# A change to a kernel

A Trainium2 kernel in raw Bass. Each change is traced through the code before it is run; then its result is given, and at the end why.

## The inputs

From the reference program:

~~~python
D_MODEL = 1024
BATCH = 1
SEQ = 256
DEPTH = 2
HEAD_DIM = 64
NA_HEADS = 8
GQA_Q_HEADS = 8
GQA_KV_HEADS = 2
GRID_W = 64
NA_WIN_ROWS = 8
NA_WIN_COLS = 16
SWA_WINDOW = 128
SWA_BLOCK = 128
ROPE_THETA = 10000.0
PEER_HEADS = 8
PEER_N_KEYS = 128
PEER_N_EXPERTS = PEER_N_KEYS * PEER_N_KEYS
PEER_TOPK = 16
PEER_KEY_DIM = 256
PEER_CHUNK = 128
N_BRANCH = 2
EPS = 1e-6
NA_WIDTH = NA_HEADS * HEAD_DIM
GQA_Q_WIDTH = GQA_Q_HEADS * HEAD_DIM
GQA_KV_WIDTH = GQA_KV_HEADS * HEAD_DIM
IN_SPLITS = (NA_WIDTH, 2 * NA_WIDTH, 3 * NA_WIDTH,
             3 * NA_WIDTH + GQA_Q_WIDTH,
             3 * NA_WIDTH + GQA_Q_WIDTH + GQA_KV_WIDTH,
             3 * NA_WIDTH + GQA_Q_WIDTH + 2 * GQA_KV_WIDTH)
IN_COLS = IN_SPLITS[-1] + N_BRANCH * D_MODEL
CTX_LEN = 256
D_MIX = D_MODEL
W_ATTN = D_MIX // 4
W_FOURIER = D_MIX // 4
W_CONV = D_MIX // 4
W_POOL = D_MIX // 4
N_Q_HEADS = W_ATTN // HEAD_DIM
N_KV_HEADS = 2
Q_PER_KV = N_Q_HEADS // N_KV_HEADS
N_FOURIER_HEADS = 4
def setup_inputs(seed=0):
    out = dict(first_inputs(seed))
    for name, value in second_inputs(seed + 1).items():
        if name != "x":
            out[name + "_2"] = value
    return out
def setup_inputs(seed=0):
    import zlib
    import numpy as np
    out = dict(_drawn_inputs(seed))
    spreads = {}
    factors = {'norm_mix': 6.101,
     'gate_bias': 8.0,
     'qk_norm': 7.759,
     'na_rpb': 3.153,
     'swa_sink': 8.0,
     'norm_ffn': 5.435,
     'g_norm1_2': 5.109,
     'g_norm2_2': 10.591,
     'q_norm_g_2': 8.0,
     'k_norm_g_2': 8.0,
     'conv_dw_b_2': 55.588,
     'conv_ln_g_2': 64.0,
     'conv_ln_b_2': 64.0,
     'pool_scale_2': 7.326}
    for name, (base, spread) in spreads.items():
        noise = np.random.default_rng([zlib.crc32(name.encode()), seed]).standard_normal(out[name].shape)
        drawn = base * np.exp(spread * noise) if base else spread * noise
        out[name] = __import__('jax').numpy.asarray(drawn.astype(out[name].dtype))
    for name, factor in factors.items():
        out[name] = (out[name] * factor).astype(out[name].dtype)
    return out
~~~

## The kernel

This version passes the check below. Parts that the changes do not touch are left out, as marked.

~~~python
import math
from contextlib import ExitStack
import numpy as np
import concourse.bass as bass
from concourse import mybir
FP32 = mybir.dt.float32
U32 = mybir.dt.uint32
ALU = mybir.AluOpType
ACT = mybir.ActivationFunctionType
AX = mybir.AxisListType
P = 128
D = 1024
KD = D // P
T = 256
TT = T // P
DEPTH = 2
EPS = 1e-6
HD = 64
NA_HEADS = 8
GQA_HEADS = 8
GRID_W = 64
GRID_H = T // GRID_W
WIN_ROWS, WIN_COLS = 8, 16
SWA_WINDOW = 128
THETA = 10000.0
KEYS = 128
TOPK = 16
PEER_HEADS = 8
HALVES = 2 * PEER_HEADS
CONV = 31
CONV_PAD = CONV // 2
POOL_WINDOWS = (2, 4, 8, 16)
D_FF = 2816
KF = D_FF // P
N_MOD = 6 * KD
# ... lines 36 to 42 stand in the diff
TM_WIDE = WIDE
MOD_PAD = P // WIDE
MOD_ROUNDS = N_MOD // (WIDE * WIDE)
MOD_STEPS = MOD_ROUNDS * KD
MOD_FIRST, MOD_NORM = (0, 3), (3, 3)
MOD_UNITS = [[u for u in range(N_GATE) if l == 0 or u not in (4, 8, 12)] for l in range(DEPTH)]
MOD_TURN, MOD_MERGE, MOD_QUERY = 1, 1, 3
MOD_AHEAD = 2
GQA_ORDER = [h for pair in zip(range(4), range(4, 8)) for h in pair]
ATT2_ORDER = [0, 2, 1, 3]
def columns(parts):
    at, out = 0, {}
    for name, n in parts:
        out[name] = (at, n)
        at += n
    return out, at
C1, C1_N = columns([
    ("ones_d", P), ("head_mean", P), ("rot1", P), ("ident", P), ("iota16", TOPK), ("eps", 1), ("cond", 2 * KD)]
    + [(f"{n}{l}", w) for l in range(DEPTH) for n, w in (
        ("b_mod", N_MOD), ("g_mix", KD), ("g_ffn", KD), ("g_qk", 4), ("gate_bias", N_GATE), ("sink", GQA_HEADS),
        ("sub_keys", 2 * KEYS))]
    + [("cos1", 2 * T), ("sin1", 2 * T), ("swa_mask", 2 * T), ("na_mask", 2 * T)])
C1_FIXED = C1["cos1"][0]
C2, C2_N = columns([(f"{n}{l}", w) for l in range(DEPTH) for n, w in (
    ("g1", KD), ("g2", KD), ("g_q", 1), ("g_k", 1), ("dw_w", 2 * CONV), ("dw_b", 2),
    ("ln_g", 2), ("ln_b", 2), ("pool_scale", 2))] + [
    ("ones_c", P), ("dft_d", 2 * P), ("dft_n", 2 * TT * T), ("pool", len(POOL_WINDOWS) * TT * T),
    ("rot2", P), ("cos2", 2 * T), ("sin2", 2 * T)])
C2_VECTORS = C2["ones_c"][0]
C2_CONTEXT = C2["rot2"][0]
TILES_MIX1 = N_MOD * KD + (N_QK1 + N_V1 + N_GATE) * KD + 2 * KD * 4 + KD * KD + HALVES * KD
TILES_MIX2 = (N_FM2 + TM_WIDE) * KD + 4 + 2 + 4 + KD * KD
TILES_FFN2 = 2 * KF * KD + KD * KF
TILES_CONTEXT = (TILES_MIX2, TILES_FFN2 + 2 * KD)
TILES_L2 = (N_FM2 + TM_WIDE) * KD + 4 + 4 + 2 + KD * KD + 2 * KF * KD + KD * KF
def blocks(tiles):
    return -(-tiles // BT)
ENDS = [sum(blocks(TILES_MIX1 + TILES_CONTEXT[m]) for m in range(l + 1)) for l in range(DEPTH)]
N_BLOCKS = -(-sum(blocks(TILES_MIX1 + TILES_CONTEXT[l]) + blocks(TILES_L2) for l in range(DEPTH)) // RING) * RING
# ... lines 82 to 88 stand in the diff
Y_AT = 4
UP_AT = 8
SIDE_AT = 2
DIAGS = 8
CONTEXT_AT = (8, 4)
FFN_AT, FFO_AT = 18, 84
def beside(l, n):
    q, last = divmod(n, GROUP)
    beat = q - CONTEXT_AT[1]
    if l == 0 or last != GROUP - 1 or q % TILE_GROUPS < 2 * Y_AT:
        return False
    return FFO_AT <= beat < FFO_AT + 2 * KD or FFN_AT <= beat < FFO_AT and q % 2 == 1
def last_beside(l, t):
    return max(n for n in range(t * SLOTS, (t + 1) * SLOTS) if beside(l, n))
ON_PE = [[n for n in range(PICKS) if not beside(l, n)] for l in range(DEPTH)]
PLACE = [{n: p for p, n in enumerate(ON_PE[l])} for l in range(DEPTH)]
CONTEXT_FM = (5, 6, 7, 8, 0, 1, 2, 3, 4)
CONTEXT_UNITS = 8
TOKEN_FM = (5, 6, 7, 8, 0, 1, 2, 3, 4)
NORMS_AFTER = 8
TAPS_FIRST = 22
TAPS_BEFORE = {4: 3, 5: 4, 6: 4, 7: 4, 8: 3}
TAPS_THEN = 10
TAPS_LAST = 3
MIX_BEFORE = ("dft", "dft", "pool")
OUT_BESIDE = 4
OUT_BEFORE_PW, OUT_AFTER_PW = {("G1", 2): (2, 3), ("G0", 3): (6,), ("G1", 3): (7,)}, ((0, 1), (4, 5))
MIX_BETWEEN = {("G0", 0): ("dft",), ("G1", 0): ("pool",), ("G0", 1): ("mean",), ("G1", 1): ("four", "four"), ("G0", 2): ("var",),
               ("G1", 2): ("plin", "plin")}
PAIRS_AHEAD = 2
PROBS = 2 * (PAIRS_AHEAD + 1)
def context_items(l):
    beats = {}
    def put(beat, name, n=1):
        beats.setdefault(beat, []).extend([name] * n)
    if l == 0:
        put(2, "cnorm")
        for i in range(N_FM2):
            put(14 + 2 * i, "cfm")
        for j in range(3):
            put(27 + 2 * j, "chn")
        for t in range(TT):
            put(34 + 3 * t, "ctm")
        for u in range(CONTEXT_UNITS):
            put(38 + 3 * u, "cS")
            put(47 + 3 * u, "cT")
            put(51 + 3 * u, "cO")
        for beat, name in ((61, "cmean"), (64, "cdft"), (67, "cdft"), (70, "cpool"), (73, "cdft"), (74, "cpool"),
                           (77, "cfour"), (78, "cfour"), (79, "cplin"), (80, "cplin"), (81, "cvar"),
                           (89, "cpw"), (90, "cpw")):
            put(beat, name)
        for n in range(KD):
            put(94 + 2 * n, "cout")
    else:
        put(2, "cfnorm")
        for j in range(KF):
            put(FFN_AT + 3 * j, "cffn")
            put(FFN_AT + 3 * j + 1, "cffn")
        for n in range(KD):
            put(FFO_AT + 2 * n, "cffo")
        for beat, name in ((107, "cknorm"), (116, "ckey"), (117, "cval"), (120, "ckn")):
            put(beat, name)
    return beats
HEADS_FIRST = 4
LATE_PIECE = 3
def late_query(h):
    return (2 * KD * (h - HEADS_FIRST + 1) - 1) // LATE_PIECE
LATE_COPY = {late_query(h) + 1: h for h in range(HEADS_FIRST, PEER_HEADS)}
LATE_SCORE = {late_query(h) + 2: h for h in range(HEADS_FIRST, PEER_HEADS)}
LATE_END = max(LATE_SCORE)
# ... lines 159 to 165 stand in the diff
        nonlocal at
        table.setdefault(name, []).extend(range(at, at + n))
        at += n
    def attention(name, units, beside=None, layer=None):
        for kind, p in attention_order(units // 2)[PAIRS_AHEAD if beside else 0:]:
            if layer is not None:
                for between in MIX_BETWEEN.get((kind, p), ()):
                    add(f"{between}{layer}")
            if kind in "TO" or kind == "S" and beside:
                add(name + kind, 2)
            elif beside:
                add(beside)
    for l in range(DEPTH):
        for name, n in (("norm", 1), ("qk", 2), ("headnorm", 1), ("qk", 1), ("headnorm", 1), ("qk", 1), ("headnorm", 1),
                        ("qk", 1), ("headnorm", 1), ("qk", 1), ("headnorm", 1), ("attS", 2), ("qk", 1), ("headnorm", 2),
                        ("val", TT), ("attS", 2), ("rot", 2), ("val", 1), ("rot", 1)):
            add("att%dS" % l if name == "attS" else f"{name}{l}", n)
        attention(f"att{l}", N_GATE, f"gate{l}")
        add(f"branch{l}", 8)
        for name, n in (("out", 4), ("fnorm", 1)):
            add(f"{name}{l}", n)
        for name in QUERY_ORDER:
            add(f"{name}{l}")
        context = context_items(l)
        for q in range(GROUPS):
            if q in LATE_SCORE:
                add(f"score{l}")
            if q + 1 in LATE_COPY:
                add(f"query{l}")
            if q == ROWS_AT:
                add(f"rows{l}", 2)
            if q == TILE_GROUPS + UP_AT // GROUP:
                add(f"ytr{l}", 2)
            for name in context.get(q - CONTEXT_AT[l], ()):
                add(name)
        add(f"ytr{l}", 2)
    for l in range(DEPTH):
        for name, n in (("fm", 1), ("norm2_", 1), ("fm", NORMS_AFTER - 1), ("hn2_", 3), ("fm", N_FM2 - NORMS_AFTER),
                        ("tm", TT), ("rot2_", 2)):
            add(f"{name}{l}", n)
        for name in MIX_BEFORE:
            add(f"{name}{l}")
        attention(f"attx{l}", 8, layer=l)
        for name, n in (("pw", 2), ("out2_", KD - OUT_BESIDE), ("ffn", 1), ("fnorm2_", 1),
                        ("ffn", 2 * KF - 1), ("ffo", 8)):
            add(f"{name}{l}", n)
    return table
def attention_order(pairs):
    steps = [("S", p) for p in range(PAIRS_AHEAD)]
    for p in range(pairs):
        steps.append(("G0", p))
        steps.append(("T", p))
        if p + PAIRS_AHEAD < pairs:
            steps.append(("S", p + PAIRS_AHEAD))
        steps.append(("G1", p))
        steps.append(("O", p))
    return steps
ITEMS = item_table()
def program(nc, stream, consts1, consts2, x_in, ctx_in, na_bias, experts, out):
    ctx = ExitStack()
    with ctx:
        def sb(name, shape, dt=FP32):
            return ctx.enter_context(nc.sbuf_tensor(name, shape, dt))
        ring = sb("ring", [P, RING, BT, P])
        x1 = sb("x1", [P, KD, T])
        h1 = sb("h1", [P, KD, T])
        c1 = sb("c1", [P, C1_FIXED])
        lent = sb("lent", [P, C1_N - C1_FIXED])
        xc = sb("xc", [P, KD, T])
        key_c = sb("key_c", [P, DEPTH, T])
        val_c = sb("val_c", [P, DEPTH, TT, P])
        small = sb("small", [P, 4 * 512])
        mx = sb("mx", [P, PROBS, 2])
        neg_mx = sb("neg_mx", [P, PROBS, 2])
        total = sb("total", [P, PROBS, 2])
        sink_e = sb("sink_e", [P, PROBS, 2])
        arena = sb("arena", [P, ARENA])
        work = [ctx.enter_context(nc.psum_tensor(f"work{b}", [P, 512], FP32)) for b in range(4)]
        sc_t = sb("sc_t", [P, KD, MOD_PAD])
        mod_row = sb("mod_row", [P, 2, 512])
        mods = sb("mods", [P, DEPTH, N_MOD, 2])
        acc = ctx.enter_context(nc.psum_tensor("acc", [P, 2 * D], FP32))
        y_acc = [acc[:, t * D:(t + 1) * D] for t in range(TT)]
        tok = [acc[:, D:2 * D].rearrange("p (k t) -> p k t", t=P), h1[:, :, 0:P]]
        used = [0]
        def carve(*shape):
            n = math.prod(shape)
            view = arena[:, used[0]:used[0] + n]
            used[0] += n
            assert used[0] <= ARENA, used[0]
# ... lines 256 to 263 left out
        after_norms = used[0]
        used[0] = 0
        merged = carve(KD, T)
        mtmp = carve(2, 2 * T)
        used[0] = 14 * T
        gates = carve(N_GATE, T)
        o1 = carve(8, T)
        assert used[0] <= after_norms
        used[0] = after_norms
# ... lines 273 to 279 left out
        used[0] = 0
        rows = carve(ROWS, 2 * D)
        down, up = rows[:, :, 0:D], rows[:, :, D:2 * D]
        lent_at = used[0]
# ... lines 284 to 286 left out
        sv = carve(2, TOPK)
        si_f = carve(2, TOPK)
        si = carve(2, TOPK).bitcast(U32)
        cand = carve(TOPK, TOPK)
        cand_rest = carve(TOPK * TOPK)
        top = carve(TOPK)
        sel = carve(TOPK).bitcast(U32)
        place_i = carve(2, TOPK).bitcast(U32)
        place_f = carve(2 * TOPK)
        eq = carve(2 * TOPK, TOPK)
        key = carve(2 * TOPK)
        expert_f = carve(TOPK)
        expert = carve(PICKS).bitcast(U32)
        expd = carve(PICKS)
        ssum = carve(HEADS)
        gate = carve(PICKS)
        dot = carve(PICKS)
        gel = carve(PICKS)
        diag = carve(DIAGS, P)
        y_row = carve(D)
        rnorm_f = carve(T)
        y_side = y_row
        spare_at = used[0]
        gx_at = spare_at - T - D - DIAGS * P
        gx = arena[:, gx_at:gx_at + KD * T].rearrange("p (k t) -> p k t", t=T)
        sq_part = eq[:, :, :].rearrange("p a b -> p (a b)")
        def lend(view, at, *shape):
            view = view[:, at:at + math.prod(shape)]
            return view.rearrange("p (a b) -> p a b", b=shape[1]) if len(shape) == 2 else view
        mod_flat = mod_row[:, :, :].rearrange("p a b -> p (a b)")
        c2_c = arena[:, lent_at:lent_at + C2_CONTEXT]
        c2_v = arena[:, spare_at:spare_at + C2_VECTORS]
        h_c = lend(lent, 0, KD, T)
        mix_c = h_c
        raw_c = lend(small, 0, 3, T)
        ca_c = lend(small, 4 * T, 2, T)
        f_c = ca_c
        cv_c = lend(small, 6 * T, 2, T)
        ab_c = lend(small, 0, TT, 2 * T)
        csq_c = lend(small, 0, 2, T)
        cs_c = lend(small, 2 * T, 2, T)
        p_c = lend(mod_flat, 0, TT, 2 * P)
        sq_c = lend(mod_flat, 0, 3, T)
        yf_c = lend(mod_flat, 2 * T, 2, T)
        prob_t_c = [lend(arena, lent_at + C2_CONTEXT, T)]
        assert C2_CONTEXT + T <= HALVES * T
        used[0] = spare_at
        glu_c = carve(2, T + 2 * CONV_PAD)
        zp_c = lend(arena, spare_at, 2, T)
        prob_c = [yf_c[:, 0, :], yf_c[:, 1, :], carve(T)]
        prob_t_c.append(carve(T))
        rs_c = [lend(small, 3 * T, T), prob_c[2], prob_t_c[1]]
        gs1_c = carve(KD)
        gs2_c = carve(KD)
        gains_c = arena[:, used[0] - 2 * KD:used[0]]
        silu_c = lend(small, 6 * T, 2, T)
        key_raw_c = lend(mod_flat, 0, T)
        key_sq_c = lend(mod_flat, T, T)
        key_rs_c = lend(mod_flat, 2 * T, T)
        def hid_c(j):
            return arena[:, lent_at + j * T:lent_at + (j + 1) * T] if j < HALVES \
                else small[:, (j - HALVES) * T:(j - HALVES + 1) * T]
        used[0] = 0
        h2 = carve(KD, T)
        mix = carve(KD, T)
        gs1 = carve(KD)
        gs2 = carve(KD)
        rnorm2 = carve(T)
        silu_a = carve(2, T)
        glu = carve(2, T + 2 * CONV_PAD)
        raw2 = carve(2, T)
        key2 = carve(2 * T)
        sq2 = carve(3, T)
        rs2 = carve(3, T)
        rtmp2 = carve(2 * T)
        v2 = carve(2 * TT, P)
        p2 = carve(TT, 2 * P)
        f2 = carve(2, T)
        ca = carve(2, T)
        cv = carve(2, T)
# ... lines 367 to 376 stand in the diff
        hid = carve(KF, T)
        csq = lend(small, 6 * T, 2, T)
        ab = lend(small, 0, TT, 2 * T)
        zp = lend(small, 4 * T, 2, T)
        def k1(name, l=""):
            at, n = C1[f"{name}{l}"]
            return c1[:, at:at + n] if at < C1_FIXED else lent[:, at - C1_FIXED:at - C1_FIXED + n]
        def k2(name, l="", view=c2):
            at, n = C2[f"{name}{l}"]
            return view[:, at:at + n]
        sems = {}
        def sem(name):
            if name not in sems:
                sems[name] = ctx.enter_context(nc.semaphore(name))
            return sems[name]
        block_full = [sem(f"block_full{s}") for s in range(RING)]
        block_free = [sem(f"block_free{s}") for s in range(RING)]
        rows_full = [sem(f"rows_full{s}") for s in range(ROWS)]
        rows_free = [sem(f"rows_free{s}") for s in range(ROWS)]
        bank_full = sem("bank_full")
        bank_free = [sem(f"bank_free{b}") for b in range(4)]
        def copied(eng, name, j):
            m = ITEMS[name][j]
            eng.wait_ge(bank_free[m % 4], m // 4 + 1)
        class Steps:
            def __init__(self, eng, name):
                self.eng, self.own, self.n = eng, f"{name}_step", {}
            def step(self, ins, name=None, last=True):
                name = name or self.own
                self.n[name] = self.n.get(name, 0) + 1
                ins.then_inc(sem(name), 1)
                if last:
                    self.eng.wait_ge(sem(name), self.n[name])
            def need(self, name, n):
                self.eng.wait_ge(sem(name), n)
            def full(self, name, j=0):
                m = ITEMS[name][j]
                self.eng.wait_ge(bank_full, m + 1)
                return work[m % 4]
            def free(self, ins, name, j=0):
                m = ITEMS[name][j]
                ins.then_inc(bank_free[m % 4], 1)
                self.eng.wait_ge(bank_free[m % 4], m // 4 + 1)
        block = ctx.enter_context(nc.Block())
        def units1(l):
            out_ = []
            for h in range(NA_HEADS + GQA_HEADS):
                base = HD * (h % 2)
                r = slice(base, base + HD)
                na = h < NA_HEADS
                q = qk1[r, h // 2 if na else 8 + (h - NA_HEADS) // 2, :]
                k = qk1[r, 4 + h // 2 if na else 12, :]
                v0 = h * HD if na else NA_HEADS * HD + base
                out_.append(dict(q=[q[:, 0:P], q[:, P:T]], k=k, nk=T,
                                 v=[v1[:, t, v0:v0 + HD] for t in range(TT)],
                                 bias=bias1[:, h, :] if na else k1("swa_mask"),
                                 sink=None if na else k1("sink", l)[:, h - NA_HEADS:h - NA_HEADS + 1],
                                 o=o1[r, h // 2, :], base=base))
            return out_
        def units2():
            out_ = []
            for i in range(4 * TT):
                s = 2 * (i // (2 * TT)) + i % 2
                t = i // 2 % TT
                base = HD * (s % 2)
                r = slice(base, base + HD)
                c = slice(t * P, (t + 1) * P)
                out_.append(dict(q=[raw2[r, s // 2, c]], k=key2[r, :], nk=2 * T,
                                 v=[v2[:, kt, base:base + HD] for kt in range(2 * TT)],
                                 bias=None, sink=None, o=mix[r, s // 2, c], base=base))
            return out_
        def score_bank(u):
            return acc[:, (u % 4) * 2 * T:(u % 4 + 1) * 2 * T]
        def unit_c(u):
            s, t = divmod(u, TT)
            base = HD * (s % 2)
            return s // 2, slice(base, base + HD), slice(t * P, (t + 1) * P)
        @block.sync
        def _(sp):
            sp.dma_start(x1[:, :, :], x_in.rearrange("k p t -> p k t")).then_inc(sem("x_loaded"), 16)
            sp.wait_ge(sem("x_loaded"), 16)
            for s in range(RING):
                sp.dma_start(ring[:, s, :, :].rearrange("p a b -> p (a b)"), stream[s, :, :])\
                  .then_inc(block_full[s], 16)
            with sp.Fori(1, N_BLOCKS // RING) as i:
                for s in range(RING):
                    sp.wait_ge(block_free[s], i)
                    sp.dma_start(ring[:, s, :, :].rearrange("p a b -> p (a b)"),
                                 stream[bass.ds(i * RING + s, 1), :, :].rearrange("a p n -> p (a n)"))\
# ... lines 466 to 470 left out
        def _(pool):
# ... lines 472 to 474 left out
            for l in range(DEPTH):
# ... lines 476 to 489 left out
                for n in range(PICKS):
                    if n % TOPK == 0:
                        pool.wait_ge(sem(f"picked{l}"), n // TOPK + 1)
                    if n == (LATE_END + 1) * GROUP + ROWS:
# ... lines 494 to 498 left out
                    m = l * PICKS + n
                    if m >= ROWS:
                        pool.wait_ge(rows_free[m % ROWS], m // ROWS)
                    pool.indirect_dma_start(rows[:, m % ROWS, :], None, experts[l],
                                            bass.IndirectOffsetOnAxis(ap=expert[:, n:n + 1], axis=0))\
                        .then_inc(rows_full[m % ROWS], 16)
                pool.wait_ge(bank_full, ITEMS["cout" if l == 0 else "cffo"][KD - 1] + 1)
                m = (l + 1) * PICKS - 1
                if l:
                    pool.dma_start(c2[:, 0:C2_VECTORS], consts2[:, 0:C2_VECTORS]).then_inc(sem("c2_loaded"), 16)
                    pool.wait_ge(rows_full[m % ROWS], 16 * (m // ROWS + 1))
                    pool.dma_start(c2[:, C2_VECTORS:C2_N], consts2[:, C2_VECTORS:C2_N]).then_inc(sem("c2_rest"), 16)
# ... lines 511 to 526 left out
        def _(pe):
# ... lines 528 to 536 left out
            def tile():
                b, j = divmod(at[0], BT)
                if j == 0:
                    pe.wait_ge(block_full[b % RING], 16 * (b // RING + 1))
                at[0] += 1
                return ring[:, b % RING, j, :]
            def read(n=1):
                for end in range(at[0] - n + 1, at[0] + 1):
                    if end % BT == 0:
                        b = end // BT - 1
                        late = any(last - RING <= b < last for last in ENDS)
                        (kept if late else owed).append(block_free[b % RING])
            def tiles(n):
                b, j = divmod(at[0], BT)
                assert j + n <= BT
                if j == 0:
                    pe.wait_ge(block_full[b % RING], 16 * (b // RING + 1))
                at[0] += n
                return ring[:, b % RING, j:j + n, :].rearrange("p a b -> p (a b)")
# ... lines 556 to 659 left out
            for l in range(DEPTH):
# ... lines 661 to 687 left out
                mod_steps(MOD_NORM[l])
                units = units1(l)
                def head_sums(j):
                    w = 2 * T if j < 6 else T
                    b = bank(f"headnorm{l}", j)
                    pe.wait_ge(sem("sq_head"), 7 * l + j + 1)
                    mm(b[:, 0:w], k1("head_mean"), sq1[:, j, 0:w], inc=bank_full)
                def scores_of(p):
                    pe.wait_ge(sem(f"qk_normed{l}"), 4)
                    score_pair(f"att{l}", units, p)
                def rotate(j):
                    w = 2 * T if j < 2 else T
                    b = bank(f"rot{l}", j)
                    pe.wait_ge(sem(f"qk_normed{l}"), 5 + j)
                    src = qk1[:, 8 + 2 * j:10 + 2 * j, :].rearrange("p a b -> p (a b)")
                    mm(b[:, 0:w], k1("rot1"), src[:, 0:w], inc=bank_full)
                def behind_pair(j):
                    if j:
                        head_sums(j - 1)
                    if j == 5:
                        scores_of(0)
                pairs(f"qk{l}", N_QK1, KD, lambda k: h1[:, k, :], first=f"h_mix{l}", after=behind_pair)
                head_sums(6)
                wide = [bank(f"val{l}", t) for t in range(TT)]
                for k in range(KD):
                    w = tiles(WIDE)
                    for t in range(TT):
                        mm(wide[t][:, :], h1[:, k, t * P:(t + 1) * P], w, k == 0, k == KD - 1,
                           inc=bank_full if k == KD - 1 else None)
                    read(WIDE)
                scores_of(1)
                rotate(0)
                rotate(1)
                b = bank(f"val{l}", TT)
                ws = [tile() for _ in range(KD)]
                for t in range(TT):
                    for k in range(KD):
                        mm(b[:, t * P:(t + 1) * P], h1[:, k, t * P:(t + 1) * P], ws[k], k == 0, k == KD - 1,
                           inc=bank_full if (t == TT - 1 and k == KD - 1) else None)
                read(KD)
                rotate(2)
                attention(f"att{l}", units, prob, prob_t, (f"rotated{l}", 3, f"val{l}", TT),
                          f"gate{l}", mod_beside)
                mod_steps(MOD_TURN)
                copied(pe, f"att{l}O", 15)
                for j in range(4):
                    for half in range(2):
                        b = bank(f"branch{l}", 2 * j + half)
                        for a in range(2):
                            group(b[:, a * T:(a + 1) * T], 4, lambda k: o1[:, 4 * half + k, :], a == 1)
                    if j == 0:
                        mod_turn(0)
                mod_steps(MOD_MERGE)
                mod_turn(1)
                pe.wait_ge(sem("merged"), 4 * (l + 1))
                pairs(f"out{l}", KD, KD, lambda k: merged[:, k, :])
                sk = k1("sub_keys", l)
                def query(h):
                    b = bank(f"query{l}", h - 1)
                    for half in range(2):
                        for k in range(KD):
                            mm(b[:, half * T:(half + 1) * T], tile(), h1[:, k, :], k == 0, k == KD - 1,
                               inc=bank_full if (half == 1 and k == KD - 1) else None)
                            read()
                def score(h):
                    b = bank(f"score{l}", h - 1)
                    copied(pe, f"query{l}", h - 1)
                    for t in range(TT):
                        for half in range(2):
                            i = 2 * t + half
                            mm(b[:, i * KEYS:(i + 1) * KEYS], qp[:, 2 * h + half, t * P:(t + 1) * P],
                               sk[:, half * KEYS:(half + 1) * KEYS], inc=bank_full if i == 3 else None)
                def first_rows():
                    pe.wait_ge(sem("mod_set"), MOD_ROUNDS * (l + 1))
                    for k in range(KD):
                        transpose_to(tok[0][:, k, :], h1[:, k, 0:P], k1("ident"), sem("tok") if k == KD - 1 else None)
                def second_rows():
                    for a in range(2):
                        b = bank(f"rows{l}", a)
                        for i in range(4):
# ... lines 768 to 774 stand in the diff
                    at_diag = PLACE[l][n]
                    pe.wait_ge(sem(f"weighed{l}"), n + 1)
                    pe.wait_ge(rows_full[s], 16 * ((l * PICKS + n) // ROWS + 1))
                    half_done = sem("half_summed") if n == PICKS - 1 else None
                    for a in range(2):
                        mm(y_acc[t][:, a * 512:(a + 1) * 512], diag[:, at_diag % DIAGS, :], up[:, s, a * 512:(a + 1) * 512],
                           j == 0, j == SLOTS - 1 and (l == 0 or t == TT - 1), inc=rows_free[s] if a else half_done)
                def late_queries():
                    for h in range(HEADS_FIRST, PEER_HEADS):
                        b = bank(f"query{l}", h - 1)
                        for half in range(2):
                            for k in range(KD):
                                mm(b[:, half * T:(half + 1) * T], tile(), h1[:, k, :], k == 0, k == KD - 1,
                                   inc=bank_full if (half == 1 and k == KD - 1) else None)
                                read()
                                yield
                ahead = at[0]
                assert ahead % BT == 0 and WIDE * WIDE == BT == 2 * KD
                at[0] += MOD_AHEAD * BT
                first_block = at[0] // BT
                ws = [tile() for _ in range(2 * KD)]
                behind = at[0]
                def first_query_raw():
                    sum_of_part(f"fnorm{l}", 2 * l + 2)
                    b = bank(f"q0_{l}", 0)
                    for half in range(2):
                        for k in range(KD):
                            if half == 0:
                                pe.wait_ge(sem("gx"), l * KD + k + 1)
                            mm(b[:, half * P:(half + 1) * P], ws[half * KD + k], gx[:, k, 0:P],
                               k == 0, k == KD - 1, inc=bank_full if (half == 1 and k == KD - 1) else None)
                        if half == 0:
                            sum_of_last(f"fnorm{l}", f"sq_ffn{l}")
                def first_query():
                    b = bank(f"q0_{l}", 1)
                    for half in range(2):
                        for k in range(KD):
                            if half == 0 and k < KD // 2:
                                pe.wait_ge(sem(f"h_ffn{l}"), k + 1)
                            elif half == 0:
                                pe.wait_ge(sem("h_ffn_pool"), l * (KD // 2) + k + 1 - KD // 2)
                            mm(b[:, half * P:(half + 1) * P], ws[half * KD + k], h1[:, k, P:2 * P],
                               k == 0, k == KD - 1, inc=bank_full if (half == 1 and k == KD - 1) else None)
                def first_score(t):
                    b = bank(f"s0_{l}", t)
                    copied(pe, f"q0_{l}", t)
                    for half in range(2):
                        mm(b[:, half * KEYS:(half + 1) * KEYS], qp[:, half, t * P:(t + 1) * P],
                           sk[:, half * KEYS:(half + 1) * KEYS], inc=bank_full if half else None)
                first_query_raw()
                at[0] = ahead
                mod_steps(1)
                first_score(0)
                mod_steps(MOD_AHEAD - 1)
                at[0] = behind
                mod_steps(MOD_QUERY - MOD_AHEAD)
                assert mod_at[0] == MOD_STEPS
                first_query()
                owed.append(block_free[first_block % RING])
                mod_turn(2)
                query(1)
                first_score(1)
                first_rows()
                for h in range(2, HEADS_FIRST):
                    query(h)
                    score(h - 1)
                score(HEADS_FIRST - 1)
                late = late_queries()
                def add_side(t):
                    m = l * PICKS + last_beside(l, t)
                    pe.wait_ge(rows_free[m % ROWS], m // ROWS + 1)
                    for a in range(2):
                        mm(y_acc[t][:, a * 512:(a + 1) * 512], k1("ident"), y_side[:, a * 512:(a + 1) * 512],
                           False, t < TT - 1, inc=sem(f"summed{l}") if a else None)
                def add_up(t, a):
                    b = bank(f"ytr{l}", 2 * t + a)
                    pe.wait_ge(sem(f"y_row{l}"), 2 * t + a + 1)
                    for i in range(4):
                        transpose_to(b[:, i * P:(i + 1) * P], y_row[:, (4 * a + i) * P:(4 * a + i + 1) * P],
                                     k1("ident"), bank_full if i == 3 else None)
# ... lines 855 to 992 left out
                for t in range(TT):
                    if t:
                        pe.wait_ge(sem(f"dotted{l}"), TILE_GROUPS)
                    for j in range(SLOTS):
# ... lines 997 to 1002 left out
                        if l and n == PICKS - 2 * GROUP:
# ... lines 1004 to 1163 left out
            at_end = N_BLOCKS // RING * 16
            for s in range(RING):
# ... lines 1166 to 1169 left out
        def _(act):
# ... lines 1171 to 1218 left out
            for l in range(DEPTH):
# ... lines 1220 to 1284 left out
                def weigh_slots(ns):
                    c = slice(ns[0], ns[-1] + 1)
                    A.step(f(gel[:, c], dot[:, c], ACT.Gelu))
                    for n in ns:
# ... lines 1289 to 1293 left out
                        if place >= DIAGS:
                            m = l * PICKS + ON_PE[l][place - DIAGS]
                            act.wait_ge(rows_free[m % ROWS], m // ROWS + 1)
# ... lines 1297 to 1444 left out
                def sums_out(t, a):
                    m = l * PICKS + (t + 1) * SLOTS - 1
# ... lines 1447 to 1450 left out
                    elif l == 0 or t == TT - 1:
                        act.wait_ge(rows_free[m % ROWS], m // ROWS + 1)
# ... lines 1453 to 1584 left out
        def _(dve):
# ... lines 1586 to 1638 left out
            for l in range(DEPTH):
# ... lines 1640 to 1767 left out
                def dots(q):
# ... lines 1769 to 1774 left out
                    for n in range(q * GROUP, (q + 1) * GROUP):
                        m = l * PICKS + n
                        V.need(f"rows_full{m % ROWS}", 16 * (m // ROWS + 1))
                        row = down[:, m % ROWS, :].rearrange("p (k t) -> p k t", t=P)
# ... lines 1779 to 1782 left out
                def add_beside(n):
                    t, j = divmod(n, SLOTS)
                    m = l * PICKS + n
                    V.need(f"weighed{l}", n + 1)
                    V.need(f"rows_full{m % ROWS}", 16 * (m // ROWS + 1))
                    if not any(beside(l, m) for m in range(t * SLOTS, n)):
                        if t:
                            V.full(f"ytr{l}", 2 * t - 1)
                        ins = v.tensor_scalar(y_side, up[:, m % ROWS, :], gel[:, n:n + 1], None, ALU.mult)
                    else:
                        ins = stt(y_side, up[:, m % ROWS, :], gel[:, n:n + 1], y_side, ALU.mult, ALU.add)
                    ins.then_inc(rows_free[m % ROWS], 1)
                    V.need(f"rows_free{m % ROWS}", m // ROWS + 1)
# ... lines 1796 to 2072 left out
def stream_parts(a):
# ... lines 2074 to 2081 left out
    def put_mixers(l, order, out_beside=0):
# ... lines 2083 to 2087 left out
        put(np.concatenate([w[:, 384:512], w[:, 1280:1536], np.zeros((D, (TM_WIDE - N_TM2) * P), w.dtype)], axis=1),
# ... lines 2089 to 2096 left out
        t = tiles_of(a["w_out_2"][l][head_columns(0, ATT2_ORDER) + list(range(256, D))], "n").reshape(KD, KD, P, P)
# ... lines 2098 to 2177 left out
def first_constants(a):
    v = {}
    v["ones_d"] = np.full((P, P), 1.0 / D)
# ... lines 2181 to 2212 left out
def second_constants(a):
# ... lines 2214 to 2253 left out
    return pack(C2, C2_N, v)
# ... lines 2255 to 2261 left out
def kernel(**inputs):
# ... lines 2263 to 2280 left out
    return np.ascontiguousarray(r.results[0]["out"].reshape(D, T).T.reshape(1, T, D))
~~~

## The check

Each version is built for the chip and then run in the instruction-level simulator with its race detector on. The run must end, and the outputs must be finite and agree with the reference within bounds. A version can fail by a data race, a semaphore race, a deadlock, NaN or inf, wrong values, a read of memory that it has not written, or a refusal by the build. The simulator fills memory that was never written with NaN and refuses most reads of bytes that still belong to an earlier tile. The race detector takes semaphore waits and drains, with what follows from them, as order. Queue order serves between TensorE's matmuls and transposes, except in the row-tile case below; on another engine it does not order a compute instruction's write after an earlier compute instruction's read, whatever the distance. It also counts as data races, when nothing orders them, two engines on one PSUM bank and 32-partition quadrant, reads included; two matmuls from different row tiles of one tiling mode into one bank and quadrant; and two Pool instructions in which different Q7 cores both read or both write the same 16 partitions, the cores being counted from each operand's start partition. A wait on an engine's compute instruction covers its earlier compute instructions. Most reads of SBUF or PSUM bytes last written under another tensor's name are refused, padding included.

## Change 1, to the kernel above

~~~diff
--- before.py
+++ after.py
@@ -36,7 +36,7 @@
 SCALE = HD ** -0.5
 MASKED = -1e30
 BT = 16
-RING = 4
+RING = 5
 N_QK1, N_V1, N_GATE = 13, 5, 2 * KD
 N_FM2, N_TM2 = 9, 3
 WIDE = 4
@@ -82,7 +82,7 @@
 SLOTS = PEER_HEADS * TOPK
 PICKS = TT * SLOTS
 HEADS = TT * PEER_HEADS
-ROWS = 8
+ROWS = 7
 GROUP = 2
 GROUPS = PICKS // GROUP
 TILE_GROUPS = SLOTS // GROUP
@@ -159,7 +159,7 @@
 ROWS_AT = late_query(PEER_HEADS - 1)
 RANKED = (2, 5, 8)
 QUERY_ORDER = ["q0_", "s0_", "q0_", "query", "s0_"] + ["query", "score"] * (HEADS_FIRST - 2) + ["score"]
-ARENA = 30960
+ARENA = 28912
 def item_table():
     at, table = 0, {}
     def add(name, n=1):
@@ -367,10 +367,10 @@
         prob2 = carve(PROBS, 2 * T)
         gx2 = carve(KD, T + 2)
         raw_bias = carve(2, 1)
-        assert used[0] <= lent_at
+        c2_at = 8 * 2 * D
         sq_part2 = rs2[:, 0, :]
-        c2 = arena[:, lent_at:lent_at + C2_N]
-        used[0] = lent_at + C2_N
+        c2 = arena[:, c2_at:c2_at + C2_N]
+        used[0] = c2_at + C2_N
         prob2_t = carve(2, 2 * T)
         yf = carve(2, T)
         cs = carve(2, T)
@@ -768,7 +768,7 @@
                             transpose_to(b[:, i * P:(i + 1) * P], h1[:, 4 * a + i, P:2 * P], k1("ident"),
                                          bank_full if i == 3 else None)
                 def slot(n):
-                    if PICKS - 5 <= n < PICKS - 1:
+                    if PICKS - 1 - RING <= n < PICKS - 1:
                         owed.append(kept.pop(0))
                     t, j = divmod(n, SLOTS)
                     s = (l * PICKS + n) % ROWS
~~~

### Trace

1. The hunks, in order.
 - `RING = 5`: one more weight block in `ring`, one more `block_full`/`block_free` pair, new moduli, new `N_BLOCKS` rounding and a wider `late` window.
 - `ROWS = 7`: one gathered-row slot fewer, one fewer `rows_full`/`rows_free` pair; `lent_at` and everything carved after it move down.
 - `ARENA = 28912`: 2048 words less.
 - `c2_at = 8 * 2 * D` replaces `lent_at` as the base of `c2`, and an assert goes away.
 - `PICKS - 1 - RING` replaces `PICKS - 5` in `slot`.

2. SBUF space. `ring` is `[P, RING, BT, P]`: a block is 16·128·4 = 8192 bytes per partition, so it grows by 8192. `arena` loses 2048·4 = 8192 bytes. The net is zero. Semaphores gain two for blocks and lose two for rows, also net zero.

3. Phase-two arena. The carves from `h2` to `raw_bias`: h2 and mix 4096, gs1 and gs2 16, rnorm2 256, silu_a 512, glu 572, raw2 512, key2 512, sq2 768, rs2 768, rtmp2 512, v2 512, p2 512, f2 512, ca 512, cv 512, prob2 3072, gx2 2064, raw_bias 2. Total: 16222. The removed assert would compare this with the new `lent_at` of 14336 and fail. The relevant limit is now `c2_at` = 16384, so `c2` does not overlap these views. `C2_N` is 176 + 3456 + 1152 = 4784, so `c2` is words 16384..21168. Then prob2_t 1024, yf 512, cs 512 and hid 5632 end at 28848, under 28912.

4. Rows-phase arena. Old `lent_at` 16384, new 14336. Everything carved from there falls by exactly 2048, as does `ARENA`; a chain that fitted before fits again. The carves from `sv` to `rnorm_f` are 4864 words, and `glu_c` to `gs2_c` a further 1100. Lines 284-286 and the phase-one carves are left out, so the phase-one total cannot be formed.

5. What does `c2` now cover in the rows phase? Relative to `lent_at` it was +0..+4784 and is now +2048..+6832. `qp` needs HALVES·T = 4096 words, and `hid_c` occupies +0..+4096 in layer 1. The first load, 176 words at +2048, lands on `hid_c(8)`. The pool first waits for `bank_full` at `ITEMS["cffo"][KD - 1] + 1`, the last matmul that reads `hid_c`, so those readers are finished.

6. The second load covers +2224..+6832. It begins after `rows_full` of the last pick. If `sv` stood directly at +4096, then gate (+5888), dot (+6144), gel (+6400) and the first 176 words of diag (+6656) would be overwritten while the final picks are still being weighed. Is `sv` there? The score copies, 512 words per head, must live somewhere, and they have no printed carve. Three carve lines stand hidden between `lent_at` and `sv`. The chain after them is 5964 words; 30960 − 16384 − 4096 − 5964 leaves 4516, which holds eight heads' scores, 4096 words, plus a small scratch. An arena cut by exactly one row slot also suggests that this chain sets its size. With 4096 score words `sv` starts at +8192, beyond +6832. The hidden lines decide it; the arithmetic favours safety.

7. In that layout the overwritten scores must be dead. The pool waited `picked{l}` up to 16 before issuing the last gathers, so the ranking that consumes scores is over. `expert`, read by the gathers, lies higher.

8. Views at `lent_at` and `spare_at`. `c2_c`, `prob_t_c`, `hid_c`, `glu_c` and `gx` shift together, so overlaps inside the rows phase do not change. `gx_at` still names the start of `diag`, and `gx` spans diag and y_row. Phase-one buffers in words 14336..16384 now lie under `qp` rather than row slot 7; `qp` is filled from the query banks, which the PE writes after attention and `out`. `gx2` now overlaps old `hid_c` words, read before `cffo` completed.

9. Row ring of 7. Gather m waits `rows_free[m % 7] >= m // 7`. m = 6: no wait. m = 7: slot 0, value 1. m = 256: slot 4, value 36; earlier uses 4, 11, ..., 249 are 36. m = 511: slot 0, value 73; uses 0..504 step 7 are 73. Consumers use the same global m. One DMA per slot semaphore is in flight, as the Trainium skill demands for completion counts by 16.

10. Does the shorter lookahead deadlock? `dots(q)` needs row 2q+1, whose gather needs row 2q−6 freed, in group q−3; formerly 2q−7, in group q−4. DVE frees only odd rows (`last != GROUP - 1` returns False), so the extra requirement is an even row freed by the PE after `weighed`. That depends on dots of group q−3, already issued. The DVE and ACT loops are partly hidden, but no printed cycle appears. The pool's special trip is n = 48+7 = 55, reached once, after slot 47 is known free, the same condition as at 56.

11. Weight ring of 5. `block_full[b % 5]` waits 16·(b//5+1); block 5 needs `block_free[0] >= 1`. The query read-ahead holds three consecutive blocks, under five. The window `last - RING <= b < last` now keeps five releases, and `slot` pops at n = 250..254, five as well. Those picks have q ≥ 125, beyond the beside beats, so `slot` runs for each. The last tile readers in layer 1 are at beat 117, q = 121, so all five are in `kept` by n = 250. In layer 0 the last `cout` is at q = 116.

12. The end. `N_BLOCKS` rounds up to a multiple of 5, and `at_end` uses the same quotient.

13. Weighing: ring counts, releases and totals agree. The riskiest new access is the `c2_rest` DMA at +2224..+6832; for the `hid_c` part the `cffo` wait closes it, and for the remainder the `picked` waits, provided the hidden carves hold the scores. If they do not, a data race on dot, gel or diag would come first. The forecast is a pass.

Verdict before the run: it passes the check (chance of passing: 72 in 100).

### Result

The version passed the check. It also gave the right result on a Trainium2 chip.

## Why change 1 passed

A near version failed with a data race:

~~~text
RaceCondition: Single-core race (core 0)
WRITE(arena) without proper synchronization with prior op READ(arena) which is PE instruction #3580, but this WRITE is only synchronized with PE instructions through #3573.
Prior Instruction I-7806 :  PE Matmult wait:S[bank_free0]>=96 out=[dt.float32@work0_set:[[512, 128], [1, 256]]] in=[dt.float32@arena_set+18992:[[28912, 128], [1, 256]], dt.float32@arena_set+9164:[[28912, 128], [1, 128]]] start_tensor_calc=True stop_tensor_calc=False tile_size=(128, 128) tile_position=(0, 0) 
[cut]
~~~

From that version to this one:

~~~diff
--- before.py
+++ after.py
@@ -371,5 +371,5 @@
         sq_part2 = rs2[:, 0, :]
         c2 = arena[:, c2_at:c2_at + C2_N]
-        used[0] = lent_at + C2_N
+        used[0] = c2_at + C2_N
         prob2_t = carve(2, 2 * T)
         yf = carve(2, T)
~~~

It could most easily have broken where the phase-two tail is laid out behind `c2`. With `ROWS = 7`, `lent_at` drops from 16384 to 14336, while `c2_at = 8 * 2 * D` keeps `c2` at 16384. `C2_N` is 4784, so `c2` covers 16384..21168. `used[0] = c2_at + C2_N` starts `prob2_t` at 21168, clear of the constants, and `hid` ends at 28848, under 28912.

The near version set `used[0] = lent_at + C2_N`, that is 19120. `prob2_t` would then cover 19120..20144, inside `c2`, and `yf` and `cs` would fill the rest up to 21168. The message's prior read fits: +18992 is `c2` offset 2608, the third window of "pool", read as 18992..19248; +9164 is `p2` plus 128. The write is not named; likely it is the attention's store into `prob2_t`, the only view in those lines that enters that range. It was synchronized with PE only through #3573, short of #3580.

The deciding rule is the code's layout: a view carved after `c2` must start past its end, because `c2` is loaded once and read in both layers, and no wait was written for an overlap. In the kernel before the change both lines used `lent_at`, which kept them consistent.

The trace in hindsight. The forecast was right. Step 3 decided it: it put `c2` at 16384..21168 and counted the tail from there to 28848, which is exactly what the near version broke. Step 1 passed over the `used[0]` line, and step 13 named a different riskiest access. Steps 4 and 6 rested on left-out carves, as did the `qp` placement in step 8; step 6's home for the scores was a guess, and step 10 rested on partly hidden loops. The pass settles for the simulator that the `c2_rest` load races with nothing and that seven row slots do not deadlock; the chip run gave the right result.

To carry over. When a shared arena's base moves and one view is pinned to its old address, recompute where every later carve starts, and check that it follows the end of the pinned view rather than the moved base.
